# A change to a kernel

A Trainium2 kernel in Tile for eight cores. Each change is traced through the code before it is run; then its result is given, and at the end why.

## The inputs

From the reference program:

~~~python
D_MODEL = 1024
BATCH = 1
SEQ = 128
DEPTH = 2
DEC_BATCH = 1
DEC_SEQ = 256
PAST_LEN = 128
GRID_W = 64
N_EVEN = (DEPTH + 1) // 2
N_ODD = DEPTH // 2
D_CONV = D_MODEL // 2
CONV_W = 3
MLA_HEADS = 8
NOPE_DIM = 64
ROPE_DIM = 32
V_DIM = (D_MODEL // 2) // MLA_HEADS
QK_DIM = NOPE_DIM + ROPE_DIM
Q_RANK = 3 * D_MODEL // 8
KV_RANK = D_MODEL // 4
AX_FREQS = ROPE_DIM // 4
ROPE_BASE = 10000.0
Q_BLOCK = 128
EV_SPLITS = [D_CONV, 2 * D_CONV, 3 * D_CONV, 3 * D_CONV + Q_RANK, 3 * D_CONV + Q_RANK + KV_RANK]
EV_IN = 3 * D_CONV + Q_RANK + KV_RANK + ROPE_DIM
EV_MIX = D_CONV + MLA_HEADS * V_DIM
CHUNK = 128
D_GM = D_MODEL
GM_GROUPS = 8
GM_CH = D_GM // GM_GROUPS
N_EXPERTS = 16
N_GROUPS = 4
EXP_PER_GROUP = N_EXPERTS // N_GROUPS
TOP_K = 2
D_EXPERT = D_MODEL // 4
EPS = 1e-6
kernel_name = "hybrid_flow_prefix_conv_mla_gmlp_moe"
_drawn_inputs = setup_float32
def setup_float32(seed: int = 0) -> dict:
    key = jax.random.key(0)
    ks = iter(jax.random.split(key, 40))
    nrm = lambda shape, sc: jax.random.normal(next(ks), shape, jnp.float32) * sc
    D = D_MODEL
    return {
        "x_prompt": nrm((BATCH, SEQ, D), 1.0),
        "x_sample": nrm((DEC_BATCH, DEC_SEQ, D), 1.0),
        "cache_ckv": nrm((DEC_BATCH, N_EVEN, PAST_LEN, KV_RANK), 1.0),
        "cache_krope": nrm((DEC_BATCH, N_EVEN, PAST_LEN, ROPE_DIM), 1.0),
        "c": nrm((DEC_BATCH, D), 1.0),
        "c_ctx": nrm((D,), 1.0),
        "w_ada": nrm((DEPTH, D, 6 * D), 0.5 * D ** -0.5),
        "b_ada": nrm((DEPTH, 6 * D), 0.02),
        "g_mix": 1.0 + nrm((DEPTH, D), 0.02),
        "g_ffn": 1.0 + nrm((DEPTH, D), 0.02),
        "g_final": 1.0 + nrm((D,), 0.02),
        "ev_w_in": nrm((N_EVEN, D, EV_IN), D ** -0.5),
        "conv_w": nrm((N_EVEN, CONV_W, D_CONV), CONV_W ** -0.5),
        "q_norm_g": 1.0 + nrm((N_EVEN, Q_RANK), 0.02),
        "w_q_up": nrm((N_EVEN, Q_RANK, MLA_HEADS * QK_DIM), Q_RANK ** -0.5),
        "kv_norm_g": 1.0 + nrm((N_EVEN, KV_RANK), 0.02),
        "w_kv_up": nrm((N_EVEN, KV_RANK, MLA_HEADS * (NOPE_DIM + V_DIM)), KV_RANK ** -0.5),
        "ev_w_out": nrm((N_EVEN, EV_MIX, D), EV_MIX ** -0.5),
        "gm_w_in": nrm((N_ODD, D, 2 * D_GM), D ** -0.5),
        "gm_v_g": 1.0 + nrm((N_ODD, D_GM), 0.02),
        "gm_w_s": nrm((N_ODD, GM_GROUPS, CHUNK, CHUNK), CHUNK ** -0.5),
        "gm_b_s": 1.0 + nrm((N_ODD, GM_GROUPS, CHUNK), 0.02),
        "gm_w_out": nrm((N_ODD, D_GM, D), D_GM ** -0.5),
        "router_w": nrm((D, N_EXPERTS), D ** -0.5),
        "router_b": nrm((N_EXPERTS,), 0.01),
        "moe_w1": nrm((DEPTH, N_EXPERTS, D, D_EXPERT), D ** -0.5),
        "moe_w3": nrm((DEPTH, N_EXPERTS, D, D_EXPERT), D ** -0.5),
        "moe_w2": nrm((DEPTH, N_EXPERTS, D_EXPERT, D), D_EXPERT ** -0.5),
    }
def setup_float32(seed=0):
    import zlib
    import numpy as np
    out = dict(_drawn_inputs(seed))
    spreads = {}
    factors = {'cache_krope': 3.249,
     'g_final': 2.916,
     'q_norm_g': 8.0,
     'kv_norm_g': 3.053,
     'gm_v_g': 2.997,
     'gm_b_s': 3.735}
    for name, (base, spread) in spreads.items():
        noise = np.random.default_rng([zlib.crc32(name.encode()), seed]).standard_normal(out[name].shape)
        drawn = base * np.exp(spread * noise) if base else spread * noise
        out[name] = __import__('jax').numpy.asarray(drawn.astype(out[name].dtype))
    for name, factor in factors.items():
        out[name] = (out[name] * factor).astype(out[name].dtype)
    return out
def setup_inputs():
    return {k: jnp.asarray(v).astype(jnp.bfloat16) for k, v in setup_float32(0).items()}
~~~

## The kernel

This version passes the check below. Parts that the changes do not touch are left out, as marked.

~~~python
import numpy as np
from concourse import mybir
import concourse.bass as bass
BF = mybir.dt.bfloat16
F32 = mybir.dt.float32
HF = mybir.dt.float16
AF = mybir.ActivationFunctionType
OP = mybir.AluOpType
X = mybir.AxisListType.X
EPS = 1e-6
SC = 96.0 ** -0.5
C8 = ("core_a", "core_b", "hbm")
# ... lines 13 to 41 left out
def kernel(tc, ins, outs):
    nc = tc.nc
    V, S, P, G, SP = nc.vector, nc.scalar, nc.tensor, nc.gpsimd, nc.sync
    groups = [list(range(8))]
    rope_dram = nc.inline_tensor(_rope_table(), name="rope_table")
    tri = np.zeros((48, 64), np.float32)
    for a in range(4):
        for i in range(4):
# ... lines 50 to 56 stand in the diff
            es[r, 2 * r + e, e] = 1.0
    esel_dram = nc.inline_tensor(es.reshape(8, 16, 256), name="expert_rows")
    def dep(inst, on):
        if on is not None:
            tc.add_manual_dep(
                inst.ins, on.ins.name,
# ... lines 63 to 72 left out
    def tables(name, on=None):
        return after(S.preload_act_table_set(name), on)
    with tc.sbuf_pool(name="sb", bufs=1) as sb, tc.sbuf_pool(name="wk", bufs=2) as wk, \
# ... lines 76 to 80 left out
        def T(shape, dt, name, tag=None):
            return sb.tile(shape, dt, name=name, tag=tag or name)
        def PA(dt=F32, shape=(128, 384)):
            return pa.tile(list(shape), dt, tag="pa", name="pat")
        def PB(dt=F32, shape=(128, 384)):
            return pb.tile(list(shape), dt, tag="pb", name="pbt")
# ... lines 87 to 101 stand in the diff
            vrs[nm] = T([n, 128], BF, "vr_" + nm)
            q.dma_start(out=vrs[nm][:], in_=ap)
# ... lines 104 to 132 stand in the diff
        pay = [32, 64, 96]
        ada_s = [T([128, n], F32, "ada_s%d" % i) for i, n in enumerate(pay)]
        ada_r = [T([128, 8, n], F32, "ada_r%d" % i) for i, n in enumerate(pay)]
# ... lines 136 to 143 stand in the diff
        hall = [[T([128, 8, 4, 48], HF, "hall%d%d" % (i, h)) for h in range(2)] for i in range(4)]
        cs = [T([16, 48], HF, "cs%d" % l) for l in range(2)]
        crv = [T([16, 8, 48], HF, "crv%d" % l) for l in range(2)]
        ys = [[None] * 4 for l in range(2)]
        yr = [[T([128, 8, 2, 48], HF, "yr%d%d" % (l, i)) for i in range(4)] for l in range(2)]
# ... lines 149 to 153 left out
        with tc.collective(replica_groups=groups, shared_outs=[t[:] for t in shared], sems=28) as cc:
            sems = list(cc.sems)
            def send(out, in_, **kw):
                s = sems.pop(0)
                n = cc.remote_dma_broadcast_einops(out, in_, remote_sem=s, **kw)
                cc.wait_inc(s, n, acquire=[out])
                return cc.last_trigger
# ... lines 161 to 164 left out
            def r8(ps):
                return ps.rearrange("p (r c) -> p r c", r=8)
            def split(hi, lo, src):
                a = S.copy(out=hi, in_=src)
                return a, V.tensor_tensor(out=lo, in0=src, in1=hi, op=OP.subtract)
# ... lines 170 to 172 left out
            def busy(n):
                ps = PB()
                for _ in range(n):
                    P.matmul(ps[:], lhsT=zs[:, 0:128], rhs=zs[:], start=True, stop=True)
            ce = T([128, 2], F32, "ce")
            S.activation(out=ce[:], in_=cv[:], func=AF.Exp, scale=-1.0)
            V.tensor_scalar(out=ce[:], in0=ce[:], scalar1=1.0, scalar2=None, op0=OP.add)
            V.reciprocal(out=ce[:], in_=ce[:])
            c32 = T([128, 2], F32, "c32")
            V.tensor_tensor(out=c32[:], in0=ce[:], in1=cv[:], op=OP.mult)
            cT = T([128, 2, 2], HF, "cT")
# ... lines 184 to 191 stand in the diff
                    P.matmul(pm[:, 4 * m:4 * m + 4], lhsT=wada[l][:, (b0 + m) * 128:(b0 + m + 1) * 128],
                             rhs=cT[:].rearrange("p a b -> p (a b)"), start=True, stop=True)
                ada.red = V.tensor_reduce(out=ada_s[i][:].rearrange("p (m v) -> p m v", v=2),
                                          in_=pm[:, 0:4 * nb].rearrange("p (m h v) -> p m v h", h=2, v=2), axis=X, op=OP.add)
                return send(ada_r[i][:], ada_s[i][:], repeat="R p f -> S p R f")
            def ada_sum(i, l, b0, nb):
                m = md[l][:, b0:b0 + nb, :]
                V.tensor_reduce(out=m.rearrange("p m v -> p (m v)"), in_=ada_r[i][:].rearrange("p r f -> p f r"), axis=X, op=OP.add)
                V.tensor_tensor(out=m, in0=m, in1=bt[:, l * 48 + b0:l * 48 + b0 + nb].unsqueeze(2).broadcast_to([128, nb, 2]), op=OP.add)
            tr_a0 = ada(0, 0, 0, 16)
            xown = [T([128, 4, 48], F32, "xown%d" % h, "xA%d" % h) for h in range(2)]
            pxo = []
            for h in range(2):
                ps = PA()
                for k in range(4):
# ... lines 207 to 212 stand in the diff
                sq = wk.tile([128, 4, 48], HF, name="sqo")
                S.activation(out=sq[:, 0:n], in_=x, func=AF.Square)
                return sq
            def sq_mm(ps, sq, n0, n, total=8, tok=False):
                for k in range(n):
                    if tok:
                        P.matmul(ps[0:48, 0:1], lhsT=sq[:, k, :], rhs=ones[:, 0:1], start=(n0 + k == 0), stop=(n0 + k == total - 1))
                        continue
                    P.matmul(ps[:], lhsT=ones[:], rhs=sq[:, k, :], start=(n0 + k == 0), stop=(n0 + k == total - 1))
# ... lines 222 to 225 left out
            def tokbc(r, n=8):
                return r[:].unsqueeze(1).broadcast_to([128, n, 48])
            def k4c(ps, n=4):
                return ps.rearrange("p (k c) -> p k c", k=n)
            sqx = [sq_act(k4c(pxo[h][:, 0:192]), 4) for h in range(2)]
            psx = rstd_begin()
# ... lines 232 to 255 stand in the diff
            def vmake(nms):
                c0 = vmake.n
                ps = PB()
                for nm in nms:
                    n = vrs[nm].shape[0]
                    vrow[nm] = (vmake.n, vmake.n + n)
                    P.matmul(ps[:, vmake.n:vmake.n + n], lhsT=vrs[nm][:], rhs=ident[0:n, 0:n], start=True, stop=True)
                    vmake.n += n
                V.tensor_copy(out=vt[:, c0:vmake.n], in_=ps[:, c0:vmake.n])
            vmake.n = 0
            def vec(nm, l=0, n=8):
                a, _ = vrow[nm]
                return vt[:, a + l * n:a + (l + 1) * n]
            pvr = PB()
# ... lines 270 to 276 stand in the diff
                                       in1=vec(g, l).unsqueeze(2).broadcast_to([128, 8, 2]), op0=OP.add, op1=OP.mult)
                return A
            def widen(src, name):
                w = T([128, 8, 48], F32, name, name[:2])
                G.tensor_copy(out=w[:, :, 0:16], in_=src[:, :, 0:1].broadcast_to([128, 8, 16]))
                G.tensor_copy(out=w[:, :, 16:48], in_=src[:, :, 1:2].broadcast_to([128, 8, 32]))
# ... lines 283 to 292 left out
            for o in range(2):
                for j, sl, n in SEG:
                    for h in range(2):
                        kb = slice(4 * h, 4 * h + 4)
                        (V if j else G).tensor_tensor(
                            out=h0[h][:, :, sl], in0=(h0 if o else xr)[h][:, :, sl],
                            in1=(mod(0, 0) if o else A0[:])[:, kb, j:j + 1].broadcast_to([128, 4, n]), op=OP.add if o else OP.mult)
            for h in range(2):
                S.copy(out=hs[0][h][:], in_=h0[h][:])
            for h in range(2):
                hs_c = V.tensor_tensor(out=h0l[h][:], in0=h0[h][:], in1=hs[0][h][:], op=OP.subtract)
            send_h(0)
# ... lines 305 to 317 stand in the diff
                for j, t in enumerate((hs[0], h0l)):
                    for k in range(8):
                        P.matmul(ps, lhsT=w[:, k, lo:lo + n], rhs=t[k // 4][:, k % 4, :], start=(j == 0 and k == 0), stop=(j == 1 and k == 7))
            pkv = PA()
            for m in range(2):
                proj2(pkv[:, m * 48:(m + 1) * 48], wi, 384 + m * 128, 128)
# ... lines 324 to 329 stand in the diff
            pq = PA()
# ... lines 331 to 379 stand in the diff
                     qf_i if i == 0 else None)
            first = None
            for h in range(4):
                cols = slice(h * 256, (h + 1) * 256)
                for p in range(2):
# ... lines 385 to 402 stand in the diff
                t = T([128, 2, 8, 256], BF, "w13_%d%d" % (l, e), "w13_%d" % e)
                w13t[l][e] = t
                for h in range(2):
                    rows = slice(512 * h, 512 * h + 512)
                    for j, nm in ((0, "moe_w1"), (1, "moe_w3")):
                        bulk(t[:, j, 4 * h:4 * h + 4], ins[nm][l, e, rows].rearrange("(k p) f -> p k f", p=128), on)
                        on = None
            def load_moe2(l, on):
                w2[l] = T([128, 2, 2, 1024], BF, "w2_%d" % l, "wB")
                for e in range(2):
                    for h in range(2):
                        bulk(w2[l][:, e, h], ins["moe_w2"][l, e, h * 128:(h + 1) * 128, :], on)
                        on = None
            wcf = wc[:].rearrange("p k i c -> p k (i c)")
            def projc(i):
                ps = PA()
                for k in range(8):
# ... lines 420 to 443 stand in the diff
                for k in range(2):
                    P.matmul(r8(pk[0:64, :]), lhsT=wkv[:, k, 0:64], rhs=kvr[:, :, 3 * j + k, :], start=(n == 0), stop=(n == 3))
# ... lines 446 to 487 stand in the diff
                mx = wk.tile([128, 1], F32, name="mx")
                V.tensor_reduce(out=mx[:], in_=psc[t][:, 0:nk], axis=X, op=OP.max)
                nm = wk.tile([128, 1], F32, name="nm")
                V.tensor_scalar(out=nm[:], in0=mx[:], scalar1=-SC, scalar2=None, op0=OP.mult)
                pe = T([128, 384], HF, "pe%d" % t)
                sm = wk.tile([128, 1], F32, name="sm")
                S.activation(out=pe[:, 0:nk], in_=psc[t][:, 0:nk], func=AF.Exp, bias=nm[:], scale=SC, accum_out=sm[:])
                st[t] = [pe, sm]
            def sm_b(t):
                nk = nks[t]
                pe, sm = st[t]
                ri = wk.tile([128, 1], F32, name="ri")
                V.reciprocal(out=ri[:], in_=sm[:])
                V.tensor_scalar(out=pe[:, 0:nk], in0=pe[:, 0:nk], scalar1=ri[:], scalar2=None, op0=OP.mult)
                ppt = PB(HF, (128, 384))
# ... lines 503 to 509 stand in the diff
                nk = nks[t]
# ... lines 511 to 544 stand in the diff
            Af = widen(gains(0, 4, "g_ffn", "A0f"), "Af0")
            Bf = widen(mod(0, 3), "Bf0")
            rwf = T([128, 8, 16], F32, "rwf")
            G.tensor_copy(out=rwf[:], in_=rw[:])
            rbf = T([48, 16], F32, "rbf")
            G.tensor_copy(out=rbf[:], in_=rb[:])
            def out_proj(l, xprev, gate, name):
                xn, pso = [], []
                pss = rstd_begin()
# ... lines 554 to 570 left out
            def modulated(xv, pss, Aw, Bw, i, want32=False):
# ... lines 572 to 583 left out
                h32 = []
# ... lines 585 to 590 left out
            def router(l, h32):
# ... lines 592 to 632 left out
                V.scalar_tensor_tensor(out=w[:], in0=er[:], scalar=1.5, in1=sg[:].rearrange("p (g e) -> p g e", e=4),
                                       op0=OP.is_lt, op1=OP.mult)
                V.tensor_tensor(out=w[:], in0=w[:], in1=gm[:].unsqueeze(2).broadcast_to([48, 4, 4]), op=OP.mult)
                den = wk.tile([48, 1], F32, name="den")
                V.tensor_reduce(out=den[:], in_=w[:].rearrange("p g e -> p (g e)"), axis=X, op=OP.add)
                V.reciprocal(out=den[:], in_=den[:])
                cw_ = wk.tile([48, 16], HF, name="cw_")
# ... lines 640 to 646 stand in the diff
                pend = []
                def flush():
                    for f, sa in pend:
                        V.tensor_tensor(out=hid[:, f, :], in0=sa[:], in1=pcb[f // 2][:], op=OP.mult)
                    del pend[:]
                pcb = []
                for f in range(4):
# ... lines 654 to 659 left out
                    for n, (ps, j, k) in enumerate(order):
                        P.matmul(r8(ps[:]), lhsT=wt[:, j, k, fs], rhs=ha[k // 4][:, :, k % 4, :], start=(k == 0), stop=(k == 7))
                        if f == 1 and n == 7:
# ... lines 663 to 665 left out
                            cs_i[0] = send(crv[l][:], cs[l][:], repeat="R e c -> S e R c")
                    sa = T([128, 384], F32, "sa%d" % (f % 3))
                    S.activation(out=sa[:], in_=p1[:], func=AF.Silu)
                    V.tensor_tensor(out=sa[:], in0=sa[:], in1=p3[:], op=OP.mult)
                    pend.append((f, sa))
                    if f == 2:
                        for e in range(2):
# ... lines 673 to 683 stand in the diff
                        pd[d] = PA()
                    for j in js:
                        P.matmul(pd[d][:], lhsT=w2[l][:, j // 2, j % 2, d * 128:(d + 1) * 128], rhs=hid[:, j, :],
# ... lines 687 to 692 stand in the diff
                        ys[l][q] = T([128, 8, 2, 48], HF, "ys%d%d" % (l, q), "ys%d" % q)
                    w2mm(d, (3,) if d < 3 else range(4))
                    yd, pr = ys[l][q][:, :, o, :], r8(pd[d][:])
                    if d < 7:
                        (V.tensor_copy if o else S.copy)(out=yd, in_=pr)
                    else:
                        S.copy(out=yd[:, 0:4], in_=pr[:, 0:4])
# ... lines 700 to 705 stand in the diff
                prev = None
                for i in range(4):
                    h, q = i // 2, i % 2
                    ps = PB()
                    for r in range(8):
                        P.matmul(ps[:, 0:96], lhsT=idh[:], rhs=yr[l][i][:, r].rearrange("p d c -> p (d c)"),
# ... lines 712 to 715 left out
                    V.tensor_tensor(out=xq, in0=ps[:, 0:96], in1=gate[:, 2 * i:2 * i + 2].rearrange("p k c -> p (k c)"), op=OP.mult)
                    V.tensor_tensor(out=xq, in0=xq, in1=xprev[h][:, 2 * q:2 * q + 2].rearrange("p k c -> p (k c)"), op=OP.add)
                    prev = sq_act(xn[h][:, 2 * q:2 * q + 2], 2)
                sq_mm(pss, prev, 6, 2, 8, tok)
                return xn, pss
            x1, ps1 = out_proj(0, xown, g2, "x1")
# ... lines 722 to 728 stand in the diff
            sk = T([128, 3, 128], HF, "sk")
            for k in range(3):
                G.tensor_copy(out=r8(sk[:, k, :]), in_=kvr[:, :, k, 0:16])
            m1 = {}
            wsT = T([128, 128], BF, "wsT")
            wgu = T([128, 8, 128], BF, "wgu")
            wgv = T([128, 8, 128], BF, "wgv")
            wsl = T([128, 128], BF, "wsl")
            bsb = T([128, 128], BF, "bsb")
# ... lines 738 to 744 stand in the diff
                SP.dma_start(out=bsb[:], in_=ins["gm_b_s"][0, 0].partition_broadcast(128))
# ... lines 746 to 772 stand in the diff
            m1["g2"] = widen(mod(1, 2), "g2_1")
            m1["Af"] = widen(m1["A1f"], "Af1")
# ... lines 775 to 781 stand in the diff
                    P.matmul(r8(ps[:]), lhsT=w[:, k, :], rhs=h1[k // 4][:, :, k % 4, :], start=(k == 0), stop=(k == 7))
            mmg(pvt, wgv, range(4))
            mmg(put, wgu, range(4))
            mmg(pvt, wgv, range(4, 8))
            mmg(put, wgu, range(4, 8))
            vgT = T([128, 384], HF, "vgT")
# ... lines 788 to 813 left out
            sgt = T([128, 3, 128], F32, "sgt")
            V.scalar_tensor_tensor(out=sgt[:], in0=psp[:].rearrange("p (t c) -> p t c", t=3), scalar=vec("vg", 0, 1),
                                   in1=bsb[:].unsqueeze(1).broadcast_to([128, 3, 128]), op0=OP.mult, op1=OP.add)
# ... lines 817 to 831 left out
                V.tensor_tensor(out=y[:], in0=x4[h][:], in1=vec("g_fin")[:, 4 * h:4 * h + 4].unsqueeze(2).broadcast_to([128, 4, 48]), op=OP.mult)
# ... lines 833 to 844 left out
        for h in range(2):
            ds = slice(512 * h, 512 * h + 512)
            SP.dma_start(out=outs[0][0, :, ds].rearrange("(r p) d -> p r d", p=16), in_=fin_r[h][0:16])
            S.dma_start(out=outs[1][0, :, ds].rearrange("(r p) d -> p r d", p=32), in_=fin_r[h][16:48])
~~~

## The check

Each version is built for the chip and then run in the instruction-level simulator with its race detector on. The run must end, and the outputs must be finite and agree with the reference within bounds. A version can fail by a data race, a semaphore race, a deadlock, NaN or inf, wrong values, a read of memory that it has not written, or a refusal by the build. The simulator fills memory that was never written with NaN and refuses most reads of bytes that still belong to an earlier tile. Tile gives a tile its slot at its first write; tiles of one tag take their slots in the order in which the code first writes them, while other ready work may be reordered; a deadlock over slots is found when the kernel is built.

## Change 1, to the kernel above

~~~diff
--- before.py
+++ after.py
@@ -50,7 +50,18 @@
             for j in range(4):
                 tri[:, a * 16 + i * 4 + j] = 1.0 if j < i else 0.0
     tri_dram = nc.inline_tensor(tri, name="tri_table")
-    eye_dram = nc.inline_tensor(np.eye(128, dtype=np.float32), name="eye_table")
+    eye_np = np.zeros((128, 192), np.float32)
+    eye_np[:, 0:128] = np.eye(128)
+    rot = np.zeros((32, 32), np.float32)
+    for a in range(2):
+        for f in range(8):
+            rot[a * 16 + 8 + f, a * 16 + f] = -1.0
+            rot[a * 16 + f, a * 16 + 8 + f] = 1.0
+    eye_np[64:96, 128:160] = np.eye(32)
+    eye_np[96:128, 128:160] = rot
+    eye_np[64:96, 160:192] = rot.T
+    eye_np[96:128, 160:192] = np.eye(32)
+    eye_dram = nc.inline_tensor(eye_np, name="eye_table")
     es = np.zeros((8, 16, 2, 128), np.float32)
     for r in range(8):
         for e in range(2):
@@ -87,15 +98,20 @@
         cv = T([128, 2], BF, "cv")
         S.dma_start(out=cv[:, 1:2], in_=ins["c"][0].unsqueeze(1))
         G.dma_start(out=cv[:, 0:1], in_=ins["c_ctx"][:].unsqueeze(1))
-        eye = T([128, 128], F32, "eye")
+        tables("natural_log_exp_and_others")
+        eye = T([128, 192], F32, "eye")
         S.dma_start(out=eye[:], in_=eye_dram[:])
         wada = [T([128, 6144], BF, "wada0", "wA"), None]
-        for i in range(2):
-            SP.dma_start(out=wada[0][:, 1024 * i:1024 * i + 1024], in_=ins["w_ada"][0, :, 1024 * i:1024 * i + 1024])
+        for a, b in ((0, 768), (768, 2048)):
+            SP.dma_start(out=wada[0][:, a:b], in_=ins["w_ada"][0, :, a:b])
         xo = T([48, 1024], BF, "xo")
         gid = G.partition_id()
         G.dma_start(out=xo[16:48, :], in_=ins["x_sample"][0, bass.ds(gid * 32, 32), :])
         G.dma_start(out=xo[0:16, :], in_=ins["x_prompt"][0, bass.ds(gid * 16, 16), :])
+        ckc = T([128, 256], BF, "ckc")
+        G.dma_start(out=ckc[:], in_=ins["cache_ckv"][0, 0])
+        krc = T([128, 64], BF, "krc")
+        G.dma_start(out=krc[:, 0:32], in_=ins["cache_krope"][0, 0])
         vrs = {}
         vrow = {}
         def vload(q, nm, ap, n):
@@ -104,29 +120,26 @@
         br = T([96, 128], BF, "br")
         SP.dma_start(out=br[:], in_=ins["b_ada"].rearrange("l (k p) -> (l k) p", p=128))
         vload(SP, "g_mix", ins["g_mix"].rearrange("l (k p) -> (l k) p", p=128), 16)
-        pid = SP.partition_id()
         wi = T([128, 8, 672], BF, "wi", "wB")
         def load_win(lo, n, hs_, on=None):
             for h in hs_:
                 dep(SP.dma_start(out=wi[:, 4 * h:4 * h + 4, lo:lo + n],
                              in_=ins["ev_w_in"][0, 512 * h:512 * h + 512, 1536 + lo:1536 + lo + n].rearrange("(k p) m -> p k m", p=128)), on if h == hs_[0] else None)
-        load_win(384, 288, (0,))
+        load_win(384, 288, (0, 1))
+        pid = SP.partition_id()
+        ropeo = T([128, 48], F32, "ropeo")
+        SP.dma_start(out=ropeo[:], in_=rope_dram[bass.ds(pid, 1)].rearrange("o p c -> (o p) c"))
         idh = T([128, 128], HF, "idh")
         ones = T([128, 128], BF, "ones")
         V.memset(ones[:], 1.0)
         sel = T([128, 64], BF, "sel")
-        for a in (64, 96):
-            for b in (0, 32):
-                G.tensor_copy(out=sel[a:a + 32, b:b + 32], in_=eye[0:32, 0:32])
+        G.tensor_copy(out=sel[64:128, :], in_=eye[64:128, 128:192])
         kv32 = T([128, 3, 48], F32, "kv32")
         G.memset(kv32[0:64, 2, :], 0.0)
         cvp = T([64, 388], F32, "cvp")
         G.memset(cvp[:], 0.0)
         epst = T([128, 1], F32, "epst")
         V.memset(epst[:], EPS)
-        dum = T([1, 1], F32, "dum")
-        V.memset(dum[:], 1.0)
-        tables("natural_log_exp_and_others")
         def rsqrt(out, ssq, n):
             S.activation(out=out, in_=ssq, func=AF.Ln, scale=1.0 / n, bias=epst[0:out.shape[0], :])
             return S.activation(out=out, in_=out, func=AF.Exp, scale=-0.5)
@@ -136,8 +149,8 @@
         md = [T([128, 48, 2], F32, "md%d" % l) for l in range(2)]
         kvs = T([128, 6, 48], HF, "kvs")
         kvr = T([128, 8, 6, 48], HF, "kvr")
-        qs = T([128, 8, 2, 48], HF, "qs")
-        qr = T([128, 8, 2, 48], HF, "qr")
+        qs = T([128, 8, 48], F32, "qs")
+        qr = T([128, 8, 48], F32, "qr")
         mix = [T([128, 8, 48], HF, "mix%d" % l, "mix") for l in range(2)]
         mixr = [T([128, 8, 48], HF, "mixr%d" % l) for l in range(2)]
         hs = [[T([128, 4, 48], HF, "hs%d%d" % (i, h)) for h in range(2)] for i in range(4)]
@@ -184,8 +197,8 @@
             V.tensor_copy(out=cT[:, 0, :], in_=c32[:])
             V.tensor_tensor(out=cT[:, 1, :], in0=c32[:], in1=cT[:, 0, :], op=OP.subtract)
             ident = T([128, 128], BF, "ident")
-            V.tensor_copy(out=ident[:], in_=eye[:])
-            V.tensor_copy(out=idh[:], in_=eye[:])
+            V.tensor_copy(out=ident[:], in_=eye[:, 0:128])
+            V.tensor_copy(out=idh[:], in_=eye[:, 0:128])
             def ada(i, l, b0, nb):
                 pm = PB()
                 for m in range(nb):
@@ -207,6 +220,15 @@
                     P.matmul(ps[:, k * 48:(k + 1) * 48], lhsT=xo[:, (4 * h + k) * 128:(4 * h + k + 1) * 128], rhs=ident[0:48, 0:48],
                              start=True, stop=True)
                 pxo.append(ps)
+            wkv = T([128, 2, 128], BF, "wkv")
+            G.dma_start(out=wkv[:], in_=ins["w_kv_up"][0].rearrange("(k p) m -> p k m", p=128))
+            vload(G, "kvg", ins["kv_norm_g"].rearrange("l (k p) -> (l k) p", p=128), 2)
+            vload(G, "qg", ins["q_norm_g"].rearrange("l (k p) -> (l k) p", p=128), 3)
+            cw = T([3, 64], BF, "cw")
+            G.dma_start(out=cw[:], in_=ins["conv_w"][0])
+            kr3 = krc[:].rearrange("p (o a h f) -> p o a h f", o=2, a=2, h=2)
+            G.tensor_copy(out=kr3[:, 1, :, 0, :], in_=kr3[:, 0, :, 1, :])
+            G.tensor_scalar(out=kr3[:, 1, :, 1, :], in0=kr3[:, 0, :, 0, :], scalar1=-1.0, scalar2=None, op0=OP.mult)
             def rstd_begin():
                 return pcp.tile([128, 48], F32, tag="pc0", name="pss_")
             def sq_act(x, n):
@@ -232,24 +254,10 @@
             for h in range(2):
                 sq_mm(psx, sqx[h], 4 * h, 4)
             rx = rstd_end(psx)
-            load_win(384, 288, (1,), ada.red)
-            ropeo = T([128, 48], F32, "ropeo")
-            SP.dma_start(out=ropeo[:], in_=rope_dram[bass.ds(pid, 1)].rearrange("o p c -> (o p) c"))
-            vload(SP, "kvg", ins["kv_norm_g"].rearrange("l (k p) -> (l k) p", p=128), 2)
-            vload(SP, "qg", ins["q_norm_g"].rearrange("l (k p) -> (l k) p", p=128), 3)
-            load_win(0, 384, (0, 1))
+            load_win(0, 384, (0, 1), ada.red)
             wqr = T([128, 3, 768], BF, "wqr", "hid")
             for k in range(3):
                 SP.dma_start(out=wqr[:, k], in_=ins["w_q_up"][0, k * 128:(k + 1) * 128, :])
-            wkv = T([128, 2, 128], BF, "wkv")
-            SP.dma_start(out=wkv[:], in_=ins["w_kv_up"][0].rearrange("(k p) m -> p k m", p=128))
-            ckc = T([128, 256], BF, "ckc")
-            SP.dma_start(out=ckc[:], in_=ins["cache_ckv"][0, 0])
-            krc = T([128, 64], BF, "krc")
-            SP.dma_start(out=krc[:, 0:32], in_=ins["cache_krope"][0, 0])
-            SP.dma_start(out=krc[:, 32:64], in_=ins["cache_krope"][0, 0])
-            cw = T([3, 64], BF, "cw")
-            SP.dma_start(out=cw[:], in_=ins["conv_w"][0])
             vt = T([128, 48], F32, "vt")
             bt = T([128, 96], F32, "bt")
             cwt = T([64, 3], F32, "cwt")
@@ -270,7 +278,24 @@
             P.matmul(pvr[:, 128:224], lhsT=br[:], rhs=ident[0:96, 0:96], start=True, stop=True)
             V.tensor_copy(out=bt[:], in_=pvr[:, 128:224])
             vmake(["g_mix"])
-            busy(9)
+            kT = T([128, 2, 512], HF, "kT")
+            vv = T([128, 4, 64], HF, "vv")
+            ckT = T([128, 2, 128], HF, "ckT")
+            pck = PB()
+            for k in range(2):
+                P.matmul(pck[:, k * 128:(k + 1) * 128], lhsT=ckc[:, k * 128:(k + 1) * 128], rhs=ident[:], start=True, stop=True)
+            S.copy(out=ckT[:].rearrange("p k c -> p (k c)"), in_=pck[:, 0:256])
+            busy(3)
+            pck2 = pcp.tile([128, 384], F32, tag="pc1", name="pck2")
+            P.matmul(pck2[64:128, 0:128], lhsT=krc[:], rhs=ident[:], start=True, stop=True)
+            for k in range(2):
+                P.matmul(pck2[0:64, 0:128], lhsT=wkv[:, k, 0:64], rhs=ckT[:, k, :], start=(k == 0), stop=(k == 1))
+            S.copy(out=kT[:, 0, 384:512], in_=pck2[:, 0:128])
+            for k in range(2):
+                P.matmul(pck2[:, 128:192], lhsT=ckT[:, k, :], rhs=wkv[:, k, 64:128], start=(k == 0), stop=(k == 1))
+            P.matmul(pck2[0:64, 192:195], lhsT=cw[:], rhs=ident[0:3, 0:3], start=True, stop=True)
+            S.copy(out=vv[:, 3, :], in_=pck2[:, 128:192])
+            busy(4)
             def gains(l, kind, g, name):
                 A = T([128, 8, 2], F32, name)
                 V.scalar_tensor_tensor(out=A[:], in0=md[l][:, kind * 8:kind * 8 + 8, :], scalar=1.0,
@@ -305,13 +330,9 @@
             for h in range(2):
                 S.copy(out=flat(xown[h]), in_=pxo[h][:, 0:192])
             wr = T([128, 8, 64], BF, "wr")
-            V.tensor_copy(out=wr[:, :, 0:32], in_=wi[:, :, 640:672])
-            k4 = wr[:, :, 0:32].rearrange("p k (a h f) -> p k a h f", a=2, h=2)
-            k4r = wr[:, :, 32:64].rearrange("p k (a h f) -> p k a h f", a=2, h=2)
-            for a in range(2):
-                V.tensor_scalar(out=k4r[:, :, a, 0, :], in0=k4[:, :, a, 1, :], scalar1=-1.0, scalar2=None, op0=OP.mult)
-                V.tensor_copy(out=k4r[:, :, a, 1, :], in_=k4[:, :, a, 0, :])
-            vmake(["kvg", "qg"])
+            V.tensor_copy(out=wr[:].rearrange("p k (o f) -> p k o f", o=2), in_=wi[:, :, 640:672].unsqueeze(2).broadcast_to([128, 8, 2, 32]))
+            V.tensor_tensor(out=kT[:, 1, 384:512], in0=pck2[:, 0:128], in1=kT[:, 0, 384:512], op=OP.subtract)
+            V.tensor_copy(out=cwt[:], in_=pck2[0:64, 192:195])
             def bulk(dst, src, on=None):
                 dep(SP.dma_start(out=dst, in_=src), on)
             def proj2(ps, w, lo, n):
@@ -324,6 +345,7 @@
             sqk = sq_act(k4c(pkv[:, 0:96], 2), 2)
             pkr = PA()
             proj2(pkr[64:128, 0:48], wr, 0, 64)
+            vmake(["kvg", "qg"])
             pskv = rstd_begin()
             sq_mm(pskv, sqk, 0, 2, 2)
             rkv = rstd_end(pskv, 256)
@@ -331,49 +353,46 @@
             for m in range(3):
                 proj2(pq[:, m * 48:(m + 1) * 48], wi, m * 128, 128)
             wq = T([128, 24, 128], BF, "wq", "w13_1")
-            def wq_prep(k):
+            for k in range(3):
                 src = wqr[:, k].rearrange("p (h m) -> p h m", h=8)
                 dst = wq[:, 8 * k:8 * k + 8]
-                (S.copy if k == 1 else V.tensor_copy)(out=dst[:, :, 0:96], in_=src)
-                q4 = src[:, :, 64:96].rearrange("p h (a b f) -> p h a b f", a=2, b=2)
-                q4r = dst[:, :, 96:128].rearrange("p h (a b f) -> p h a b f", a=2, b=2)
-                for a in range(2):
-                    V.tensor_scalar(out=q4r[:, :, a, 0, :], in0=q4[:, :, a, 1, :], scalar1=-1.0, scalar2=None, op0=OP.mult)
-                    V.tensor_copy(out=q4r[:, :, a, 1, :], in_=q4[:, :, a, 0, :])
+                V.tensor_copy(out=dst[:, :, 0:96], in_=src)
+                V.tensor_copy(out=dst[:, :, 96:128], in_=src[:, :, 64:96])
+            wc = T([128, 8, 3, 64], BF, "wc", "wgu")
+            def load_wc(i, on):
+                bulk(wc[:, :, i, :], ins["ev_w_in"][0, :, bass.ds(pid * 64 + i * 512, 64)].rearrange("(k p) m -> p k m", p=128), on)
+            load_wc(1, hs_c)
+            load_wc(2, None)
             V.tensor_tensor(out=kv32[64:128, 2, :], in0=pkr[64:128, 0:48], in1=ropeo[64:128, :], op=OP.mult)
             kvg = vec("kvg", 0, 2)
             for j in range(2):
                 V.scalar_tensor_tensor(out=kv32[:, j, :], in0=pkv[:, j * 48:(j + 1) * 48], scalar=kvg[:, j:j + 1], in1=rkv[:],
                                        op0=OP.mult, op1=OP.mult)
-            kv_i = split(kvs[:, 0:3, :], kvs[:, 3:6, :], kv32[:])[0]
-            tr_kv = send(kvr[:], kvs[:], repeat="R p f c -> S p R f c")
-            wc = T([128, 8, 3, 64], BF, "wc", "wgu")
-            for i in (1, 2, 0):
-                bulk(wc[:, :, i, :], ins["ev_w_in"][0, :, bass.ds(pid * 64 + i * 512, 64)].rearrange("(k p) m -> p k m", p=128), kv_i if i == 1 else None)
+            S.copy(out=kvs[:, 0:3, :], in_=kv32[:])
             q32 = T([128, 3, 48], F32, "q32")
             V.tensor_tensor(out=q32[:], in0=k4c(pq[:, 0:144], 3),
                             in1=vec("qg", 0, 3).unsqueeze(2).broadcast_to([128, 3, 48]), op=OP.mult)
+            kv_i = V.tensor_tensor(out=kvs[:, 3:6, :], in0=kv32[:], in1=kvs[:, 0:3, :], op=OP.subtract)
+            tr_kv = send(kvr[:], kvs[:], repeat="R p f c -> S p R f c")
+            load_wc(0, kv_i)
             qhl = T([128, 2, 3, 48], HF, "qhl")
             split(qhl[:, 0], qhl[:, 1], q32[:])
-            wq_prep(0)
-            wq_prep(1)
-            wq_prep(2)
             sqq = sq_act(k4c(pq[:, 0:144], 3), 3)
-            psq = rstd_begin()
-            sq_mm(psq, sqq, 0, 3, 3)
+            busy(5)
+            pqu = PA()
+            for h in range(8):
+                for j in range(2):
+                    for k in range(3):
+                        P.matmul(pqu[:, h * 48:(h + 1) * 48], lhsT=wq[:, k * 8 + h, :], rhs=qhl[:, j, k, :],
+                                 start=(j == 0 and k == 0), stop=(j == 1 and k == 2))
+                if h == 1:
+                    psq = rstd_begin()
+                    sq_mm(psq, sqq, 0, 3, 3)
             rq = rstd_end(psq, 384)
             tq = T([128, 48], F32, "tq")
             V.tensor_tensor(out=tq[:], in0=rq[:], in1=ropeo[:], op=OP.mult)
-            pqu = PA()
-            for h in range(8):
-                for k in range(3):
-                    for j in range(2):
-                        P.matmul(pqu[:, h * 48:(h + 1) * 48], lhsT=wq[:, k * 8 + h, :], rhs=qhl[:, j, k, :],
-                                 start=(j == 0 and k == 0), stop=(j == 1 and k == 2))
-            qf = T([128, 8, 48], F32, "qf", "xr2")
-            V.tensor_tensor(out=qf[:], in0=pqu[:].rearrange("p (h c) -> p h c", h=8), in1=tokbc(tq), op=OP.mult)
-            qf_i = split(qs[:, :, 0, :], qs[:, :, 1, :], qf[:])[0]
-            tr_q = send(qr[:], qs[:], rearrange="R p S h c -> S p R h c")
+            qf_i = V.tensor_tensor(out=qs[:], in0=pqu[:].rearrange("p (h c) -> p h c", h=8), in1=tokbc(tq), op=OP.mult)
+            tr_q = send(qr[:], qs[:], rearrange="R p S h -> S p R h")
             wo = [T([128, 8, 1024], BF, "wo0", "wo"), None]
             for i in range(4):
                 bulk(wada[0][:, 2048 + 1024 * i:3072 + 1024 * i], ins["w_ada"][0, :, 2048 + 1024 * i:3072 + 1024 * i],
@@ -385,18 +404,18 @@
                     bulk(wo[0][64 * p:64 * p + 64, :, cols],
                          ins["ev_w_out"][0, 512 * p:512 * p + 512, cols].rearrange("(k p) m -> p k m", p=64), first)
                     first = None
-            for q, nm, ap, n in ((SP, "g_ffn", ins["g_ffn"].rearrange("l (k p) -> (l k) p", p=128), 16),
-                                 (SP, "g_fin", ins["g_final"].rearrange("(k p) -> k p", p=128), 8),
-                                 (SP, "vg", ins["gm_v_g"][:, :], 1)):
+            for q, nm, ap, n in ((G, "g_ffn", ins["g_ffn"].rearrange("l (k p) -> (l k) p", p=128), 16),
+                                 (G, "g_fin", ins["g_final"].rearrange("(k p) -> k p", p=128), 8),
+                                 (G, "vg", ins["gm_v_g"][:, :], 1)):
                 vload(q, nm, ap, n)
             rw = T([128, 8, 16], BF, "rw")
-            SP.dma_start(out=rw[:], in_=ins["router_w"].rearrange("(k p) e -> p k e", p=128))
+            G.dma_start(out=rw[:], in_=ins["router_w"].rearrange("(k p) e -> p k e", p=128))
             rb = T([48, 16], BF, "rb")
-            SP.dma_start(out=rb[:], in_=ins["router_b"][:].partition_broadcast(48))
+            G.dma_start(out=rb[:], in_=ins["router_b"][:].partition_broadcast(48))
             trit = T([48, 64], F32, "trit")
-            SP.dma_start(out=trit[:], in_=tri_dram[:])
+            G.dma_start(out=trit[:], in_=tri_dram[:])
             eself = T([16, 2, 128], F32, "eself", "bt_")
-            SP.dma_start(out=eself[:], in_=esel_dram[bass.ds(pid, 1)].rearrange("o e (a m) -> (o e) a m", a=2))
+            G.dma_start(out=eself[:], in_=esel_dram[bass.ds(gid, 1)].rearrange("o e (a m) -> (o e) a m", a=2))
             w2 = [None] * 2
             w13t = [[None] * 2 for _ in range(2)]
             def load_moe13(l, e, on):
@@ -420,24 +439,9 @@
                     P.matmul(r8(ps[0:64, :]), lhsT=wcf[:, k, i * 64:(i + 1) * 64], rhs=hall[0][k // 4][:, :, k % 4, :],
                              start=(k == 0), stop=(k == 7))
                 return ps
-            kT = T([128, 2, 512], HF, "kT")
-            vv = T([128, 4, 64], HF, "vv")
-            ckT = T([128, 2, 128], HF, "ckT")
-            pck = PB()
-            for k in range(2):
-                P.matmul(pck[:, k * 128:(k + 1) * 128], lhsT=ckc[:, k * 128:(k + 1) * 128], rhs=ident[:], start=True, stop=True)
-            S.copy(out=ckT[:].rearrange("p k c -> p (k c)"), in_=pck[:, 0:256])
-            pck2 = PB()
-            P.matmul(pck2[64:128, 0:128], lhsT=krc[:], rhs=ident[:], start=True, stop=True)
-            for k in range(2):
-                P.matmul(pck2[0:64, 0:128], lhsT=wkv[:, k, 0:64], rhs=ckT[:, k, :], start=(k == 0), stop=(k == 1))
-            split(kT[:, 0, 384:512], kT[:, 1, 384:512], pck2[:, 0:128])
-            pck3 = PB()
-            for k in range(2):
-                P.matmul(pck3[:, 0:64], lhsT=ckT[:, k, :], rhs=wkv[:, k, 64:128], start=(k == 0), stop=(k == 1))
-            P.matmul(pck3[0:64, 64:67], lhsT=cw[:], rhs=ident[0:3, 0:3], start=True, stop=True)
-            S.copy(out=vv[:, 3, :], in_=pck3[:, 0:64])
-            V.tensor_copy(out=cwt[:], in_=pck3[0:64, 64:67])
+            pcg = projc(1)
+            cg = T([64, 384], F32, "cg", "sgt")
+            S.copy(out=cg[:], in_=pcg[0:64, :])
             pk = PA()
             n = 0
             for j in range(2):
@@ -446,42 +450,47 @@
                     n += 1
             for j in range(2):
                 P.matmul(r8(pk[64:128, :]), lhsT=sel[64:128, :], rhs=kvr[64:128, :, 3 * j + 2, :], start=(j == 0), stop=(j == 1))
-            split(kT[:, 0, 0:384], kT[:, 1, 0:384], pk[:])
-            pvT = PA()
-            n = 0
-            for j in range(2):
-                for k in range(2):
-                    P.matmul(r8(pvT[0:64, :]), lhsT=wkv[:, k, 64:128], rhs=kvr[:, :, 3 * j + k, :], start=(n == 0), stop=(n == 3))
-                    n += 1
-            vT = T([64, 384], HF, "vT")
-            S.copy(out=r8(vT[:, 0:128]), in_=r8(pvT[0:64, :])[:, :, 0:16])
-            S.copy(out=r8(vT[:, 128:384]), in_=r8(pvT[0:64, :])[:, :, 16:48])
-            pvv = PB(HF, (128, 3, 64))
-            for t in range(3):
-                P.transpose(pvv[:, t, :], vT[:, t * 128:(t + 1) * 128], idh[0:64, 0:64])
+            pvv = PB(F32, (128, 3, 64))
+            for t, (rs, cols) in enumerate(((slice(0, 8), slice(0, 16)), (slice(0, 4), slice(16, 48)), (slice(4, 8), slice(16, 48)))):
+                n = 0
+                for j in range(2):
+                    for k in range(2):
+                        P.matmul(pvv[:, t, :], lhsT=kvr[:, rs, 3 * j + k, cols], rhs=wkv[:, k, 64:128], start=(n == 0), stop=(n == 3))
+                        n += 1
+            pvi = projc(2)
+            qT = T([128, 2, 384], HF, "qT")
+            qseg = ((slice(128, 384), slice(16, 48)), (slice(0, 128), slice(0, 16)))
+            for o, c in qseg:
+                S.copy(out=r8(qT[:, 0, o]), in_=qr[:, :, c])
+            S.copy(out=kT[:, 0, 0:384], in_=pk[:])
+            for o, c in qseg:
+                V.tensor_tensor(out=r8(qT[:, 1, o]), in0=qr[:, :, c], in1=r8(qT[:, 0, o]), op=OP.subtract)
+            V.tensor_tensor(out=kT[:, 1, 0:384], in0=pk[:], in1=kT[:, 0, 0:384], op=OP.subtract)
             S.copy(out=vv[:, 0:3, :], in_=pvv[:])
-            qT = T([128, 2, 384], HF, "qT")
-            for j in range(2):
-                V.tensor_copy(out=r8(qT[:, j, 128:384]), in_=qr[:, :, j, 16:48])
-                V.tensor_copy(out=r8(qT[:, j, 0:128]), in_=qr[:, :, j, 0:16])
             po = pcp.tile([128, 384], F32, tag="pc1", name="po")
             psc = {}
             tiles = (1, 2, 0)
             nks = {0: 128, 1: 384, 2: 384}
-            for t in tiles:
-                pss = psc[t] = PA()
-                pairs = ((0, 0), (1, 0), (0, 1))
-                for n, (a, b) in enumerate(pairs):
+            def score(t, pairs, n):
+                pss = psc[t]
+                for a, b in pairs:
                     ql = qT[:, a, t * 128:(t + 1) * 128]
                     kk = r8(kT[:, b, 0:384])
                     if t == 0:
                         P.matmul(r8(pss[:, 0:128]), lhsT=ql, rhs=kk[:, :, 0:16], start=(n == 0), stop=(n == 2))
                     else:
                         P.matmul(r8(pss[:, 0:256]), lhsT=ql, rhs=kk[:, :, 16:48], start=(n == 0), stop=(n == 2))
-                if t:
-                    for n, (a, b) in enumerate(pairs):
-                        P.matmul(pss[:, 256:384], lhsT=qT[:, a, t * 128:(t + 1) * 128], rhs=kT[:, b, 384:512],
-                                 start=(n == 0), stop=(n == 2))
+                    n += 1
+            for t in tiles:
+                psc[t] = PA()
+            for t in (1, 2):
+                for n, (a, b) in enumerate(((0, 0), (1, 0), (0, 1))):
+                    P.matmul(psc[t][:, 256:384], lhsT=qT[:, a, t * 128:(t + 1) * 128], rhs=kT[:, b, 384:512],
+                             start=(n == 0), stop=(n == 2))
+                score(t, ((0, 0), (1, 0)), 0)
+            for t in (1, 2):
+                score(t, ((0, 1),), 2)
+            score(0, ((0, 0), (1, 0), (0, 1)), 0)
             st = {}
             def sm_a(t):
                 nk = nks[t]
@@ -503,7 +512,7 @@
                 for j in range(nk // 128):
                     P.transpose(ppt[:, j * 128:(j + 1) * 128], pe[:, j * 128:(j + 1) * 128], idh[:])
                 pT = T([128, 384], HF, "pT%d" % t)
-                (S.copy if t == 1 else V.tensor_copy)(out=pT[:, 0:nk], in_=ppt[:, 0:nk])
+                S.copy(out=pT[:, 0:nk], in_=ppt[:, 0:nk])
                 st[t].append(pT)
             def sm_c(t):
                 vt0 = 0 if t == 0 else 1
@@ -511,34 +520,30 @@
                 for j in range(nk // 128):
                     P.matmul(po[64:128, t * 128:(t + 1) * 128], lhsT=vv[:, vt0 + j, :], rhs=st[t][2][:, j * 128:(j + 1) * 128],
                              start=(j == 0), stop=(j == nk // 128 - 1))
-            sm_a(1)
-            sm_a(2)
-            pcg = projc(1)
-            cg = T([64, 384], F32, "cg", "sgt")
-            S.copy(out=cg[:], in_=pcg[0:64, :])
-            sm_b(1)
-            sm_a(0)
-            pvi = projc(2)
-            sm_b(2)
             for sl, o, m in ((slice(0, 16), 1, 128), (slice(16, 48), 131, 256)):
                 V.tensor_tensor(out=r8(cvp[:, o:o + m]), in0=r8(pvi[0:64, :])[:, :, sl], in1=r8(cg[:])[:, :, sl], op=OP.mult)
             cy = T([64, 386], F32, "cy", "ug")
-            G.tensor_scalar(out=cy[:], in0=cvp[:, 0:386], scalar1=cwt[:, 0:1], scalar2=None, op0=OP.mult)
+            S.activation(out=cy[:], in_=cvp[:, 0:386], func=AF.Copy, scale=cwt[:, 0:1])
+            sm_a(1)
+            sm_a(2)
+            sm_a(0)
+            pb_ = projc(0)
+            sm_b(1)
+            sm_b(2)
             sm_c(1)
             sm_b(0)
+            sm_c(2)
+            sm_c(0)
             V.scalar_tensor_tensor(out=cy[:], in0=cvp[:, 1:387], scalar=cwt[:, 1:2], in1=cy[:], op0=OP.mult, op1=OP.add)
             V.scalar_tensor_tensor(out=cy[:], in0=cvp[:, 2:388], scalar=cwt[:, 2:3], in1=cy[:], op0=OP.mult, op1=OP.add)
-            sm_c(2)
-            pb_ = projc(0)
-            sm_c(0)
-            ada(1, 0, 16, 32)
             for sl, o, m in ((slice(0, 16), 0, 128), (slice(16, 48), 130, 256)):
                 V.tensor_tensor(out=mix[0][0:64, :, sl], in0=r8(pb_[0:64, :])[:, :, sl], in1=r8(cy[:, o:o + m]), op=OP.mult)
             for sl, o, m in ((slice(16, 48), 128, 256), (slice(0, 16), 0, 128)):
                 S.copy(out=mix[0][64:128, :, sl], in_=r8(po[64:128, o:o + m]))
-            busy(8)
             tr_m0 = send(mixr[0][:], mix[0][:], rearrange="R p S f -> S p R f")
             load_moe13(0, 0, tr_m0)
+            ada(1, 0, 16, 32)
+            busy(8)
             ada_sum(1, 0, 16, 32)
             vmake(["g_ffn", "g_fin", "vg"])
             g2 = widen(mod(0, 2), "g2_0")
@@ -640,7 +645,7 @@
                 V.tensor_scalar(out=cw_[:], in0=w[:].rearrange("p g e -> p (g e)"), scalar1=den[:], scalar2=None, op0=OP.mult)
                 return cw_
             cs_i = [None]
-            def moe(l, h32, mid, post):
+            def moe(l, h32, last, post):
                 ha = hall[1 + 2 * l]
                 hid = T([128, 4, 384], HF, "hid%d" % l, "hid")
                 cw_ = router(l, h32)
@@ -673,11 +678,9 @@
                             pe_ = pcp.tile([128, 384], F32, tag="pc%d" % e, name="pcb")
                             P.matmul(pe_[:], lhsT=esel[:, e, :], rhs=crv[l][:].rearrange("e r c -> e (r c)"), start=True, stop=True)
                             pcb.append(pe_)
-                        mid()
                     if f >= 2:
                         flush()
                 tables("natural_log_exp_and_others")
-                post()
                 pd = {}
                 def w2mm(d, js):
                     if d not in pd:
@@ -687,6 +690,7 @@
                                  start=(j == 0), stop=(j == 3))
                 for d in range(3):
                     w2mm(d, range(3))
+                last()
                 for d in range(8):
                     q, o = d // 2, d % 2
                     if o == 0:
@@ -700,6 +704,8 @@
                         V.tensor_copy(out=yd[:, 4:8], in_=pr[:, 4:8])
                     if o == 1:
                         send(yr[l][q][:], ys[l][q][:], rearrange="R p S d f -> S p R d f")
+                    if d == 4:
+                        post()
             def moe_sum(l, xprev, gate, name, tok=False):
                 xn = [T([128, 4, 48], F32, name + str(h), "xA%d" % h) for h in range(2)]
                 pss = rstd_begin()
@@ -722,7 +728,6 @@
             busy(8)
             h32, tr_h1 = modulated(x1, ps1, Af, Bf, 1, True)
             load_moe13(0, 1, tr_h1[1])
-            load_moe2(0, None)
             esel = T([16, 2, 128], HF, "esel")
             G.tensor_copy(out=esel[:], in_=eself[:])
             g5 = widen(mod(0, 5), "g5_0")
@@ -738,7 +743,8 @@
             def loads1():
                 wada[1] = T([128, 6144], BF, "wada1", "wA")
                 for i in range(6):
-                    bulk(wada[1][:, i * 1024:(i + 1) * 1024], ins["w_ada"][1, :, i * 1024:(i + 1) * 1024], cs_i[0] if i == 0 else None)
+                    bulk(wada[1][:, i * 1024:(i + 1) * 1024], ins["w_ada"][1, :, i * 1024:(i + 1) * 1024])
+                load_moe2(0, None)
                 SP.dma_start(out=wgv[:], in_=ins["gm_w_in"][0, :, bass.ds(pid * 128 + 1024, 128)].rearrange("(k p) m -> p k m", p=128))
                 SP.dma_start(out=wgu[:], in_=ins["gm_w_in"][0, :, bass.ds(pid * 128, 128)].rearrange("(k p) m -> p k m", p=128))
                 SP.dma_start(out=wsl[:], in_=ins["gm_w_s"][0, 0])
@@ -746,27 +752,14 @@
                 wo[1] = T([128, 8, 1024], BF, "wo1", "wo")
                 for h in range(8):
                     bulk(wo[1][:, h], ins["gm_w_out"][0, h * 128:(h + 1) * 128, :])
-            def mid0():
-                loads1()
-                ada(2, 1, 0, 48)
-                pst = PB(HF, (128, 384))
-                for k in range(2):
-                    P.transpose(pst[:, k * 128:(k + 1) * 128], sk[:, k, :], idh[:])
-                P.transpose(pst[:, 256:288], sk[64:96, 2, :], idh[64:96, 64:96])
-                sto = T([128, 288], BF, "sto")
-                S.copy(out=sto[:], in_=pst[:, 0:288])
-                SP.dma_start(out=outs[2][0, 0], in_=sto[:, 0:256])
-                SP.dma_start(out=outs[3][0, 0], in_=sto[:, 256:288])
-                pws = PB(BF, (128, 128))
-                P.transpose(pws[:], wsl[:], ident[:])
-                S.copy(out=wsT[:], in_=pws[:])
             def post0():
                 ada_sum(2, 1, 0, 48)
                 m1["A1m"] = gains(1, 1, "g_mix", "A1m")
                 m1["A1f"] = gains(1, 4, "g_ffn", "A1f")
                 m1["Am"] = widen(m1["A1m"], "Am1")
                 m1["Bm"] = widen(mod(1, 0), "Bm1")
-            moe(0, h32, mid0, post0)
+            loads1()
+            moe(0, h32, lambda: ada(2, 1, 0, 48), post0)
             x2, ps2 = moe_sum(0, x1, g5, "x2")
             _, tr_h2 = modulated(x2, ps2, m1["Am"], m1["Bm"], 2)
             tables("gelu_and_others")
@@ -775,7 +768,18 @@
             m1["Bf"] = widen(mod(1, 3), "Bf1")
             m1["g5"] = widen(mod(1, 5), "g6_1")
             h1 = hall[2]
-            busy(12)
+            pst = PB(HF, (128, 384))
+            for k in range(2):
+                P.transpose(pst[:, k * 128:(k + 1) * 128], sk[:, k, :], idh[:])
+            P.transpose(pst[:, 256:288], sk[64:96, 2, :], idh[64:96, 64:96])
+            sto = T([128, 288], BF, "sto")
+            S.copy(out=sto[:], in_=pst[:, 0:288])
+            SP.dma_start(out=outs[2][0, 0], in_=sto[:, 0:256])
+            SP.dma_start(out=outs[3][0, 0], in_=sto[:, 256:288])
+            pws = PB(BF, (128, 128))
+            P.transpose(pws[:], wsl[:], ident[:])
+            S.copy(out=wsT[:], in_=pws[:])
+            busy(10)
             pvt, put = PA(), PA()
             def mmg(ps, w, ks):
                 for k in ks:
~~~

### Trace

1. Hunks in order.
- Eye table: [128,192], with rotation blocks in rows 64:128, columns 128:192.
- Loads: `tables` moved up; `ckc` and `krc[:,0:32]` on G.
- `load_win(384,288,(0,1))` early, `pid` and `ropeo` early, `sel` one copy, `dum` gone.
- `qs`/`qr` become F32 [128,8,48].
- `ident`/`idh` take `eye[:,0:128]`.
- `wkv`, `kvg`, `qg`, `cw` on G; `kr3` fills `krc[:,32:64]`.
- Cached K/V work moved up, `pck2` in `pc1`.
- `wr` and `wq` are plain duplicates; `load_wc`; q path sends F32.
- Small vectors on G, `eself` by `gid`.
- Attention: `pvv` computed directly, `score`, new `sm_a`/`sm_b` order, `cy` on S.
- MoE: `mid` becomes `last`, `post` at `d == 4`, `loads1` before `moe`; state output and `wsT` moved to layer 1.

2. Rotation algebra. Let R be the rotation, u = x·cos in kv32 rows 64:96, v = x·sin in 96:128. The new `wr` holds no rotation, so v is unrotated. `pk[64:128]` is `sel.T @ kvr`. Columns 0:32 give u + Σ rot[p,m] v_p. With `rot[a*16+8+f, a*16+f] = -1`, entry (a,0,f) receives −v(a,1,f), and (a,1,f) receives +v(a,0,f). That is the old `k4r`, so the rows are k = u + Rv, provided the sine is equal for both halves. The table function is left out; equal angles in a rotate-half pair are what the old formula needs to be a rotation. Columns 32:64 give `rot.T` on u plus v = Rᵀu + v = Rᵀk, as RᵀR = I. The query rows are q·cos and q·sin, so the score is (q cos)·k + (q sin)·Rᵀk = (q cos + R(q sin))·k, the old score.

3. Cache half. `kr3[:,1,:,0,:] = kr3[:,0,:,1,:]` and the −1.0 copy into `[:,1,:,1,:]` give Rᵀk: (a,0,f) gets k(a,1,f), (a,1,f) gets −k(a,0,f). Views: 2·2·2·8 = 64 columns. Each G core touches its own partitions, and the read waits on the `krc` DMA through Tile. `outs[3]` takes `sk[64:96,2]`, which is u as before.

4. `pck2`, one bank of `pc1`. Writes: [64:128, 0:128], then [0:64, 0:128] over two k, then columns 128:192, then 192:195 on [0:64]. Does a later start=True damage the earlier sums? The Trainium skill's PSUM page says a first_mm clears bits over the bank, not data, and each earlier group has finished. `S.copy(out=kT[:, 0, 384:512]...)` lies between PE writes to that bank; Tile serializes same-bank pairs of two engines. The later V reads (kT low part, `cwt`) precede `po`'s first write in `sm_c`, which waits for that slot's release.

5. First writers. `wr` reads `wi[:,:,640:672]`, both halves loaded by `load_win(384, 288, (0, 1))`; broadcast shape [128,8,2,32] equals the output. `vmake(["kvg","qg"])` comes after its G loads and before `vec("kvg",0,2)`. `cw`, `wkv`, `ckc` and `ident` all precede `pck`. `load_wc(1, hs_c)` follows the assignment of `hs_c` and the definition of `bulk`; all three `wc` slices are written before `projc`.

6. Query send. `qs[:]` takes [128,8,48] from `pqu`; "R p S h -> S p R h" sends head S, landing as rank-major [128,8,48]. Bytes: 8·48·4 = 1536, equal to 8·2·48·2. In the `pqu` loop `psq` is written after h=1 in tag `pc0`, another bank, and no `pqu` group is open at that point. `qT[:,0,o]` writes 128:384 from 16:48 (8×32) and 0:128 from 0:16 (8×16): the whole row, then the low part.

7. `pvv`. lhsT `kvr[:, rs, 3*j+k, cols]` has free sizes 8×16, 4×32, 4×32, each 128; partition stays dim 0. Output [128,64], n runs 0..3. Order: sample tile 1 is ranks 0:4, tile 2 ranks 4:8, matching score columns r·32+c; `vv[:,3]` is the cache. Is a stationary operand with two free dims legal? Operands carry step/num pairs per dim, and 128 columns is the array width. The Trainium skill does not state a 2-D restriction; this remains a small builder risk.

8. `score`. For t=1: columns 256:384 with n=0,1,2, closed; then n=0 and 1 on 0:256. t=2 does the same in its own bank. Then n=2 closes each. No start reaches a bank with an open group. t=0 runs n=0..2 at once.

9. PA slots. First-write order is pcg, pk, pvi, psc1, psc2, psc0, pb_. The pool size is left out, but three `pd` tiles are live together in `w2mm`. With three, psc1 follows pcg's copy, psc2 follows the `kT` subtract, and psc0 needs `pvi`'s last read: the `cvp` multiply, which needs only pvi and cg. It does not depend on psc0, so it can run first. pb_ follows psc1's exponent.

10. `wk` slots, bufs=2. Three `sm_a` now precede `sm_b(1)`, so three `sm` tiles meet two slots. Does the third hang? `sm` of t=0 is first written by the S exponent, which waits for `V.reciprocal(out=ri[:], in_=sm[:])` of t=1. That needs only the t=1 exponent; on V the earlier mx0/nm0 wait for psc0 and exponent 1, never for exponent 0. So V reaches the reciprocal. No cycle is formed.

11. `cy`: AF.Copy with `scale=cwt[:,0:1]`, 64 partitions. The ScalarE page gives scale as an immediate or a per-partition pointer, and copy is in every table set.

12. MoE. `loads1` no longer uses `cs_i[0]`, which would still be None there. `wada1` (tag wA) waits for `ada(1,0,16,32)`, already issued; `w2[0]` (wB) waits for `wi` readers; `wo1` for `out_proj(0)`; `wgu` for `projc`. `last()` sends 96 columns; `post0` sums after d=4, before `modulated(x2...)` reads `m1["Am"]`. The second `moe` call is left out; two positional functions still fit. `wsT` is written in the moved block ahead of `mmg`, and the spatial product follows.

13. Nothing shown is certain to fail. The riskiest access is the third `sm` tile in two slots, closed by the t=1 reciprocal depending only on the t=1 exponent; next is the two-dim lhsT of `pvv`. The forecast is a pass, with the remaining risk in a build refusal or slot deadlock.

Verdict before the run: it passes the check (chance of passing: 75 in 100).

### Result

The version was refused by the build.

~~~text
AssertionError: matmul: the stationary operand (lhsT) lowers to [[2304, 128], [288, 8], [1, 16]], which must be a [K, M] pattern with exactly one free dimension (got 3 dims including the partition dim); slice or rearrange lhsT so its free dims merge (the compiler back end: "RHS AP can only have one free dimension")
~~~

## Trying a fix

Step 7 raised this operand but leaned to legal. In the message, 2304 = 8·6·48 is the partition step of `kvr` over 128 partitions, 288 = 6·48 is the step over 8 ranks, and 16 is the contiguous prompt tokens. That is `kvr[:, rs, 3*j+k, cols]` at t=0, which the change made `lhsT`; since 288 is not 16, its two free dims cannot merge. At t=1 and t=2 the pattern would be [288, 4], [1, 32], the same slip. The other printed stationary operands have one free dimension. The repair can supply tokens contiguously. Packing `kvr` once, in score order, mends all three tiles and keeps the direct `pvv` product; returning to `vT` and its transposes would undo it.

~~~diff
--- before.py
+++ after.py
@@ -451,10 +451,15 @@
             for j in range(2):
                 P.matmul(r8(pk[64:128, :]), lhsT=sel[64:128, :], rhs=kvr[64:128, :, 3 * j + 2, :], start=(j == 0), stop=(j == 1))
+            kvt = T([128, 4, 384], HF, "kvt", "hid")
+            for j in range(2):
+                for k in range(2):
+                    for o, c in ((slice(0, 128), slice(0, 16)), (slice(128, 384), slice(16, 48))):
+                        (G if j else V).tensor_copy(out=r8(kvt[:, 2 * j + k, o]), in_=kvr[:, :, 3 * j + k, c])
             pvv = PB(F32, (128, 3, 64))
-            for t, (rs, cols) in enumerate(((slice(0, 8), slice(0, 16)), (slice(0, 4), slice(16, 48)), (slice(4, 8), slice(16, 48)))):
+            for t in range(3):
                 n = 0
                 for j in range(2):
                     for k in range(2):
-                        P.matmul(pvv[:, t, :], lhsT=kvr[:, rs, 3 * j + k, cols], rhs=wkv[:, k, 64:128], start=(n == 0), stop=(n == 3))
+                        P.matmul(pvv[:, t, :], lhsT=kvt[:, 2 * j + k, t * 128:(t + 1) * 128], rhs=wkv[:, k, 64:128], start=(n == 0), stop=(n == 3))
                         n += 1
             pvi = projc(2)
~~~

Each `lhsT` is now 128 contiguous columns, and the fp16 copies change no value. `kvt` needs 3072 bytes per partition inside tag `hid`, which `wqr` already sizes at 4608; the `wq` copies end `wqr` before, and `hid0` comes after the `pvv` products. The first refusal hid everything later: the third `sm` in two slots, the `PA` order and the pointer-scaled Copy remain untested. These hold most of the risk, and a pass is somewhat likelier than not. Chance of passing: 66 in 100.

The patched version passed the check.

The run confirms that packing the tokens cures the refusal for the check, and that the slot and Copy questions named in the forecast stop neither build nor simulation; the patched version was not run on a chip. The patch keeps the direct `pvv` product but gives up reading `kvr` in place: eight copies now stand between the receive and those matmuls. Sharing the tag `hid` was not tested alone.

## Why change 1 failed

The rule that decides the case comes from the message: a stationary operand has exactly one free dimension. Two free dims merge only when the outer step equals the inner step times its count. Before the change `kvr` entered these products as `rhs`, with `wkv[:, k, 64:128]` as `lhsT`, and the transposes took contiguous slices of `vT`. The change gave `kvr` the other role.

On a chip. The build refuses this version, so no program exists and nothing reaches a chip.

The trace in hindsight. Step 7 reached the place and asked the right question, but left it as "a small builder risk" when the dims it had just counted already did not merge. It argued that operands carry step/num pairs per dim and that 128 columns is the array width. Neither says what the builder accepts for `lhsT`. Step 13 ranked it second, behind a slot question that step 10 had already closed; the patched version passed with that slot order unchanged.

The printed code gave a warning. In the other visible matmuls `kvr` and `hall` with rank and column dims appear only as `rhs`, while each `lhsT` is a slice or tile with one free dim, such as `wkv[:, k, 0:64]` or `w[:, k, lo:lo + n]`. This hunk moves `kvr` from one role to the other. That warning shows where to look; the rule itself had to be known from the builder.

To carry over. When a change gives a matmul a new `lhsT`, by swapping the operands or by slicing one differently, write out that slice as step and count pairs and check that its free dims merge into one. The total of 128 columns does not show this.
